# A change to a kernel

A Trainium2 kernel in Tile. Each change is traced through the code before it is run; then its result is given, and at the end why.

## The inputs

From the reference program:

~~~python
D_MODEL = 1024
BATCH = 1
SEQ = 1024
DEPTH = 2
CHUNK = 64
RMS_EPS = 1e-6
M_HEADS = 4
M_HEAD_DIM = D_MODEL // 4
M_WIDTH = M_HEADS * M_HEAD_DIM
CONV_K = 4
P_GROUPS = 4
P_WINDOWS = (2, 4, 8, 16)
P_GROUP_DIM = D_MODEL // 4
P_WIDTH = P_GROUPS * P_GROUP_DIM
A_IN = 3 * M_WIDTH + 2 * M_HEADS + 2 * P_WIDTH
A_OUT_IN = M_WIDTH + P_WIDTH
C_HEADS = 8
QK_NOPE = 128
QK_ROPE = 64
QK_HEAD = QK_NOPE + QK_ROPE
V_HEAD = 128
Q_LORA = 384
KV_LORA = 256
C_WIDTH = C_HEADS * V_HEAD
C_IN = Q_LORA + KV_LORA + QK_ROPE + C_WIDTH
ROPE_THETA = 10000.0
Q_BLOCK = 128
N_A = (DEPTH + 1) // 2
N_C = DEPTH // 2
kernel_name = 'hybrid_mlstm_pool_mla_stream'
_drawn_inputs = setup_inputs
def setup_inputs(seed: int = 0) -> dict:
    key = jax.random.key(seed)
    ks = list(jax.random.split(key, 32))
    f32 = jnp.float32
    def normal(shape, scale):
        return jax.random.normal(ks.pop(), shape, f32) * scale
    def gain(shape):
        return 1.0 + normal(shape, 0.02)
    x = normal((BATCH, SEQ, D_MODEL), 1.0)
    offsets = jax.random.randint(ks.pop(), (BATCH, 1), 0, 64) * CHUNK
    positions = (offsets + jnp.arange(SEQ)[None, :]).astype(jnp.int32)
    a_b_if = jnp.concatenate([normal((N_A, M_HEADS), 0.1),
                              jnp.linspace(3.0, 6.0, M_HEADS)[None, :] + normal((N_A, M_HEADS), 0.1)], axis=-1)
    return {
        'x': x,
        'positions': positions,
        'a_norm_g': gain((N_A, D_MODEL)),
        'a_w_in': normal((N_A, D_MODEL, A_IN), D_MODEL ** -0.5),
        'a_b_if': a_b_if,
        'a_conv_w': normal((N_A, CONV_K, M_WIDTH), CONV_K ** -0.5),
        'a_conv_b': normal((N_A, M_WIDTH), 0.02),
        'a_w_q': normal((N_A, M_HEADS, M_HEAD_DIM, M_HEAD_DIM), M_HEAD_DIM ** -0.5),
        'a_w_k': normal((N_A, M_HEADS, M_HEAD_DIM, M_HEAD_DIM), M_HEAD_DIM ** -0.5),
        'a_w_v': normal((N_A, M_HEADS, M_HEAD_DIM, M_HEAD_DIM), M_HEAD_DIM ** -0.5),
        'a_head_norm_g': gain((N_A, M_WIDTH)),
        'a_skip': gain((N_A, M_WIDTH)),
        'a_pool_w': normal((N_A, P_GROUPS, P_GROUP_DIM, P_GROUP_DIM), P_GROUP_DIM ** -0.5),
        'a_pool_scale': 1.0 + normal((N_A, P_WIDTH), 0.1),
        'a_w_out': normal((N_A, A_OUT_IN, D_MODEL), A_OUT_IN ** -0.5),
        'c_norm_g': gain((N_C, D_MODEL)),
        'c_w_in': normal((N_C, D_MODEL, C_IN), D_MODEL ** -0.5),
        'c_q_norm_g': gain((N_C, Q_LORA)),
        'c_kv_norm_g': gain((N_C, KV_LORA)),
        'c_w_uq': normal((N_C, Q_LORA, C_HEADS * QK_HEAD), Q_LORA ** -0.5),
        'c_w_ukv': normal((N_C, KV_LORA, C_HEADS * (QK_NOPE + V_HEAD)), KV_LORA ** -0.5),
        'c_qn_g': gain((N_C, QK_HEAD)),
        'c_kn_g': gain((N_C, QK_HEAD)),
        'c_w_out': normal((N_C, C_WIDTH, D_MODEL), C_WIDTH ** -0.5),
    }
def setup_inputs(seed=0):
    import zlib
    import numpy as np
    out = dict(_drawn_inputs(seed))
    spreads = {}
    factors = {'a_norm_g': 3.109,
     'a_conv_b': 4.9,
     'a_head_norm_g': 8.0,
     'a_skip': 8.0,
     'c_norm_g': 8.0,
     'c_q_norm_g': 8.0,
     'c_kv_norm_g': 8.0,
     'c_qn_g': 8.0,
     'c_kn_g': 8.0}
    for name, (base, spread) in spreads.items():
        noise = np.random.default_rng([zlib.crc32(name.encode()), seed]).standard_normal(out[name].shape)
        drawn = base * np.exp(spread * noise) if base else spread * noise
        out[name] = __import__('jax').numpy.asarray(drawn.astype(out[name].dtype))
    for name, factor in factors.items():
        out[name] = (out[name] * factor).astype(out[name].dtype)
    return out
~~~

## The kernel

This version passes the check below. Parts that the changes do not touch are left out, as marked.

~~~python
import numpy as np
from contextlib import ExitStack
import concourse.bacc as bacc
import concourse.bass as bass
import concourse.tile as tile
from concourse import mybir
from concourse.bass_utils import run_bass_kernel_spmd
from concourse.masks import make_identity
F32 = mybir.dt.float32
F32R = mybir.dt.float32r
I32 = mybir.dt.int32
AF = mybir.ActivationFunctionType
ALU = mybir.AluOpType
PSUM = bass.MemoryType.PSUM
DRAM = bass.MemoryType.DRAM
AX = mybir.AxisListType
P = 128
S = 1024
D = 1024
NT = S // P
KD = D // P
HALF = 512
EPS = 1e-6
M_HEADS = 4
HD = 256
# ... lines 26 to 28 left out
ROPE = 64
QKH = NOPE + ROPE
QL = 384
KVL = 256
QL_T = QL // P
KVL_T = KVL // P
A_XM, A_OM, A_GATE, A_ZM, A_XP, A_ZP = 0, 1024, 2048, 2056, 3080, 4104
C_CQ, C_CKV, C_KPE, C_Z = 0, QL, QL + KVL, QL + KVL + ROPE
# ... lines 37 to 41 left out
OUT_AHEAD = 3
PAD = 15
TRI = (0, 512, 896, 1152, 1280)
# ... lines 45 to 52 left out
    for _ in range(n):
# ... lines 54 to 64 left out
def hybrid(tc, ins, consts, out, dbg=None):
    nc = tc.nc
    ctx = ExitStack()
    with ctx:
        _hybrid(ctx, tc, nc, ins, consts, out, dbg)
def _hybrid(ctx, tc, nc, ins, consts, out, dbg):
    V, A, G, T, SY = nc.vector, nc.scalar, nc.gpsimd, nc.tensor, nc.sync
    x_in = ins["x"][0]
    out_d = out[0]
    def pool(name, bufs=1, **kw):
        return tc.tile_pool(name=name, bufs=bufs, reuse_waits="tile", **kw)
    cp = ctx.enter_context(tc.tile_pool(name="const", bufs=1))
    dp = ctx.enter_context(tc.tile_pool(name="dram", bufs=1, space=DRAM))
    pmm = ctx.enter_context(tc.tile_pool(name="pmm", bufs=5, space=PSUM))
    ptr = ctx.enter_context(tc.tile_pool(name="ptr", bufs=3, space=PSUM))
    y_d = dp.tile([2 * D, S], F32, name="y_d")
# ... lines 81 to 92 stand in the diff
    def add_rows(name, ap, n):
        nonlocal at
        pieces.append((at, n, ap))
        col[name] = at
        at += n
    add_rows("conv_w", ins["a_conv_w"][0].rearrange("c (k p) -> (c k) p", p=P), 32)
    add_rows("conv_b", ins["a_conv_b"].rearrange("o (k p) -> (o k) p", p=P), 8)
    add_rows("head_g", ins["a_head_norm_g"].rearrange("o (k p) -> (o k) p", p=P), 8)
    add_rows("skip", ins["a_skip"].rearrange("o (k p) -> (o k) p", p=P), 8)
    add_rows("pool_s", ins["a_pool_scale"].rearrange("o (k p) -> (o k) p", p=P), 8)
    add_rows("c_norm_g", ins["c_norm_g"].rearrange("o (k p) -> (o k) p", p=P), 8)
    add_rows("q_norm_g", ins["c_q_norm_g"].rearrange("o (k p) -> (o k) p", p=P), QL_T)
    add_rows("kv_norm_g", ins["c_kv_norm_g"].rearrange("o (k p) -> (o k) p", p=P), KVL_T)
    add_rows("qn_g", ins["c_qn_g"][:, 0:NOPE], 1)
# ... lines 107 to 119 left out
    def split(hi, lo, src, hi_eng="pool"):
        if hi_eng == "pool":
            i = G.tensor_scalar(hi, src, 1.0, 1.0, ALU.mult, ALU.mult)
        elif hi_eng == "act":
            i = A.copy(hi, src)
        else:
            i = V.tensor_copy(hi, src)
        return i, V.tensor_tensor(lo, src, hi.bitcast(F32), ALU.subtract)
    def split_scaled(hi, lo, src, scale):
        A.activation(hi, src, AF.Copy if isinstance(scale, float) else AF.Identity, scale=scale)
        V.scalar_tensor_tensor(lo, src, scale, hi.bitcast(F32), ALU.mult, ALU.subtract)
    def split_psum(hi, lo, src):
        A.copy(hi, src)
        V.tensor_tensor(lo, src, hi.bitcast(F32), ALU.subtract)
    def mm3(acc, terms, start=True, stop=True):
        n = len(terms)
        for i, ((lh, ll), (rh, rl)) in enumerate(terms):
            T.matmul(acc, lh, rh, start=start and i == 0, stop=False)
            T.matmul(acc, lh, rl, start=False, stop=False)
            T.matmul(acc, ll, rh, start=False, stop=stop and i == n - 1)
    wpool = {}
    def wload(shape, src, hi_eng="pool", own=None, into=None):
        n = int(np.prod(shape[1:]))
        queue = wpool.get("queue", SY)
        wp, WN, nst, nsp = wpool["now"] if own is None else own
        sp_, nst = wpool.get("stage", (wp, nst)) if own is None else (wp, nst)
        st = sp_.tile([P, WN], F32, name="w_st", tag="w_st", bufs=nst)
        if into is not None:
            flat = "p k n -> p (k n)"
            queue.dma_start(st[:, :n].rearrange("p (k n) -> p k n", n=shape[2]), src)
            split(into[0][:].rearrange(flat), into[1][:].rearrange(flat), st[:, :n], hi_eng)
            return into
        hi = wp.tile([P, WN], F32R, name="w_hi", tag="w_hi", bufs=nsp)
        lo = wp.tile([P, WN], F32R, name="w_lo", tag="w_lo", bufs=nsp)
        if len(shape) == 3:
            sv = st[:, :n].rearrange("p (k n) -> p k n", n=shape[2])
            hv = hi[:, :n].rearrange("p (k n) -> p k n", n=shape[2])
            lv = lo[:, :n].rearrange("p (k n) -> p k n", n=shape[2])
        else:
            sv, hv, lv = st[:, :n], hi[:, :n], lo[:, :n]
        queue.dma_start(sv, src)
        insts = split(hi[:, :n], lo[:, :n], st[:, :n], hi_eng)
        if wpool.pop("behind", None):
            for i in insts:
                tc.keep_in_program_order(i)
        return hv, lv
    def rstd_of(dst, ssq, n):
        V.tensor_scalar(dst, ssq, 1.0 / n, EPS, ALU.mult, ALU.add)
        shape = list(dst.shape)
        G.tensor_tensor(dst, dst, mhalf[:shape[0], 0:1].to_broadcast(shape), ALU.pow)
    mhalf = cp.tile([P, 1], F32, name="mhalf")
    V.memset(mhalf[:], -0.5)
    w_in = ins["a_w_in"][0]
    wctx = ExitStack()
    wpool["now"] = (wctx.enter_context(pool("weights")), 4 * (HD + 8), 2, 3)
# ... lines 175 to 182 stand in the diff
    bs = hp.tile([P, NT, 4], F32, name="bs", bufs=1)
    wst = hp.tile([P, 4, 4], F32, name="wst", bufs=1)
    wint = hp.tile([P, 4, 4], F32, name="wint", bufs=1)
    pcorr = hp.tile([P, 4, 16], F32, name="pcorr", bufs=1)
    vones = hp.tile([P, 2], F32, name="vones", bufs=1)
    vzero = hp.tile([P, 2], F32, name="vzero", bufs=1)
    def om_weights(h, parts=(0, 1)):
        width = HD + (8 if h == M_HEADS - 1 else 0)
        c0 = A_OM + h * HD
        res = []
        for kk in parts:
            wh, wl = wload([P, 4, width], w_in[kk * 512:(kk + 1) * 512, c0:c0 + width].rearrange("(k p) n -> p k n", p=P))
            res += [(wh[:, k, :], wl[:, k, :]) for k in range(4)]
# ... lines 196 to 204 stand in the diff
    def new_sig():
        sig = hp.tile([P, NT, HD], F32, name="sig", tag="sig", bufs=1)
# ... lines 207 to 217 stand in the diff
            A.activation(sq[:], xts[j][:], AF.Square, accum_out=rs[:])
            rstd_of(rs[:], rs[:], D)
            return rs
        def x_scale(j, rs):
            V.scalar_tensor_tensor(xts[j][:], xts[j][:], rs[:], gbc[:], ALU.mult, ALU.mult)
# ... lines 223 to 232 stand in the diff
        V.memset(vones[:, 0:1], 1.0)
# ... lines 234 to 265 stand in the diff
        for _ in range(n):
            if next(gen, gen) is gen:
                return
    def y_store(row0, half, src):
        SY.dma_start(y_d[row0:row0 + P, half * HALF:(half + 1) * HALF], src)
    def xm_pieces(h, xm, ws=(None, None)):
        for f in range(2):
            x0 = xm[f]
            V.memset(x0[:, PAD - 3:PAD], 0.0)
            def use(half, ps):
# ... lines 276 to 285 stand in the diff
            A.activation(acc, xm[f][:, t0 + PAD:t0 + PAD + HALF], AF.Identity,
                         bias=gcol("conv_b", ft), scale=gcol("conv_w", 3 * 8 + ft))
            for tap in range(3):
                V.scalar_tensor_tensor(acc, xm[f][:, t0 + PAD - 3 + tap:t0 + PAD - 3 + tap + HALF], gcol("conv_w", tap * 8 + ft),
# ... lines 290 to 351 stand in the diff
            return t[0:p, at:at + n]
        def small(n=NT):
            return area(0, n * 4).rearrange("p (n h) -> p n h", h=4)
        a1, a2, a3, lf = small(), small(), small(), small()
        V.scalar_tensor_tensor(a1[:], f_v, -1.0, f_v, ALU.mult, ALU.max)
        A.activation(a1[:], a1[:], AF.Exp, scale=-1.0)
        V.tensor_scalar(a2[:], a1[:], 1.0, None, ALU.add)
        A.activation(a3[:], a2[:], AF.Ln)
        V.scalar_tensor_tensor(a1[:], a2[:], -1.0, a1[:], ALU.add, ALU.subtract)
        V.reciprocal(a2[:], a2[:])
        V.tensor_tensor(a1[:], a1[:], a2[:], ALU.mult)
        V.tensor_tensor(a3[:], a3[:], a1[:], ALU.subtract)
        V.scalar_tensor_tensor(lf[:], f_v, 0.0, a3[:], ALU.min, ALU.subtract)
# ... lines 365 to 370 left out
        ps = ptr.tile([P, 512], F32, name="g_ps", tag="tr")
# ... lines 372 to 410 left out
        for i in range(NT):
# ... lines 412 to 415 left out
            dst = rr[:, :, c, TRI[ii] // P:TRI[ii + 1] // P].rearrange("p h j -> p j h")
            V.tensor_tensor(dst, a1[:, 0:n, :], r[:, i:i + n, :], ALU.add)
        pq = ptr.tile([P, 512], F32, name="g_pq", tag="tr")
        T.transpose(pq[0:80, 0:P], rr[:].rearrange("p h c n -> p (h c n)"), ident[:])
        rrow = area(1, P, 80)
        V.tensor_copy(rrow[:], pq[0:80, 0:P])
        SY.dma_start(rr_d[:].rearrange("h c (n p) -> (h c n) p", p=P), rrow[:])
        for i in range(4):
            V.tensor_tensor(a1[:, i, :], base[:, 4, :], base[:, i, :], ALU.subtract)
            V.tensor_tensor(a2[:, i, :], base[:, 4 + i, :], base[:, 4, :], ALU.subtract)
        V.tensor_tensor(a1[:, 0:4, :], a1[:, 0:4, :], bs[:, 0:4, :], ALU.add)
        mb = carry[:, 4, :].unsqueeze(1).broadcast_to([P, 4, 4])
        V.tensor_tensor(a1[:, 0:4, :], a1[:, 0:4, :], mb, ALU.subtract)
        A.activation(wst[:], a1[:, 0:4, :], AF.Exp)
# ... lines 430 to 456 stand in the diff
            vl = hb.tile([P, 4, HD + 2], F32R, name="vl", tag="vl", bufs=1)
            V.tensor_copy(vh[:, :, HD:HD + 2], vones[:].unsqueeze(1).broadcast_to([P, 4, 2]))
            V.tensor_copy(vl[:, :, HD:HD + 2], vzero[:].unsqueeze(1).broadcast_to([P, 4, 2]))
            self.vh, self.vl = vh, vl
            for jj in range(2):
                ps = pmm.tile([P, 512], F32, name="v_ps", tag="mm")
                for j2 in range(2):
                    js = slice((2 * jj + j2) * P, (2 * jj + j2 + 1) * P)
                    mm3(ps[:, j2 * HD:(j2 + 1) * HD],
                        [((xh[:, k, js], xl[:, k, js]), (wv[0][:, k, :], wv[1][:, k, :])) for k in range(2)])
                pv = ps[:].rearrange("p (j d) -> p j d", d=HD)
                split_psum(vh[:, 2 * jj:2 * jj + 2, 0:HD], vl[:, 2 * jj:2 * jj + 2, 0:HD], pv)
                yield
        def q(self, ws):
# ... lines 471 to 473 left out
            for f in range(2):
                fs = slice(f * P, (f + 1) * P)
# ... lines 476 to 478 left out
        def decay(self):
            h, c, rb = self.h, self.c, self.rb
            for i in range(4):
                tr = slice(TRI[i], TRI[i + 1])
# ... lines 483 to 485 left out
        def scores(self):
            rb, kh, kl, qh, ql = self.rb, self.kh, self.kl, self.qh, self.ql
            self.sh = sh = hb.tile([P, TRI[4]], F32R, name="sh", tag="sh", bufs=1)
            self.sl = sl_ = hb.tile([P, TRI[4]], F32R, name="sl", tag="sl", bufs=1)
            for i in range(4):
                n = HALF - i * P
                ks = slice(i * P, (i + 1) * P)
                tr = slice(TRI[i], TRI[i + 1])
# ... lines 494 to 497 left out
        def update(self):
            h, xc, vh, vl = self.h, self.xc, self.vh, self.vl
# ... lines 500 to 511 left out
            for i in range(4):
                for f, acc in enumerate((acc0, acc1)):
                    fs = slice(f * P, (f + 1) * P)
# ... lines 515 to 518 left out
        def outputs(self, sig):
            h, c, sh, sl_, vh, vl, qh, ql = self.h, self.c, self.sh, self.sl, self.vh, self.vl, self.qh, self.ql
            self.hs = hs = hb.tile([P, 4, HD], F32, name="hs", tag="hs", bufs=1)
            ssq = hb.tile([P, 4], F32, name="h_ssq", tag="h_ssq", bufs=2)
            for j in range(4):
# ... lines 524 to 526 left out
                for i in range(j + 1):
                    o = TRI[i] + (j - i) * P
                    terms.append(((sh[:, o:o + P], sl_[:, o:o + P]), (vh[:, i, :], vl[:, i, :])))
                mm3(ps[:, 0:HD + 2], terms)
                num = ps
                if self.state is not None:
                    sth, stl = self.state
                    pi = ptr.tile([P, 512], F32, name="i_ps", tag="tr")
                    js = slice(j * P, (j + 1) * P)
                    mm3(pi[:, 0:HD + 2], [((qh[:, k, js], ql[:, k, js]), (sth[:, k, :], stl[:, k, :])) for k in range(2)])
                    num = hb.tile([P, HD + 2], F32, name="num", tag="num", bufs=1)
                    A.activation(num[:], pi[:, 0:HD + 2], AF.Copy, scale=wint[:, j, h:h + 1])
                    V.tensor_tensor(num[:], ps[:, 0:HD + 2], num[:], ALU.add)
                den = num[:, HD:HD + 1]
                dn = hb.tile([P, 1], F32, name="dn", tag="dn", bufs=4)
                V.scalar_tensor_tensor(dn[:], den, -1.0, emt[:, tj, h:h + 1], ALU.mult, ALU.max)
# ... lines 543 to 550 stand in the diff
            rstd_of(rs[:], ssq[:], HD)
            for j in range(4):
                V.tensor_scalar(hs[:, j, :], hs[:, j, :], rs[:, j:j + 1], None, ALU.mult)
        def turn(self, xc):
            h, hs = self.h, self.hs
            for f in range(2):
                pt = ptr.tile([P, 512], F32, name="hT_ps", tag="tr")
                for j in range(4):
                    T.transpose(pt[:, j * P:(j + 1) * P], hs[:, j, f * P:(f + 1) * P], ident[:])
                V.scalar_tensor_tensor(xc[:, f, :], pt[:], gcol("head_g", 2 * h + f), xc[:, f, :], ALU.mult, ALU.add)
    def skip_scale(h, xc):
        for f in range(2):
            A.activation(xc[:, f, :], xc[:, f, :], AF.Copy, scale=gcol("skip", 2 * h + f))
    def head_w(name, h):
        return wload([P, 2, HD], ins[name][0, h].rearrange("(k p) n -> p k n", p=P))
    def qk_weights(h, res):
        wt = []
        for name in ("a_w_q", "a_w_k"):
            wp, WN, nst, nsp = wpool["now"]
            st = wp.tile([P, WN], F32, name="w_st", tag="w_st", bufs=nst)
            sv = st[:, 0:2 * HD].rearrange("p (k n) -> p k n", n=HD)
            SY.dma_start(sv, ins[name][0, h].rearrange("(k p) n -> p k n", p=P))
            hi = wp.tile([P, WN], F32R, name="w_hi", tag="w_hi", bufs=nsp)
            lo = wp.tile([P, WN], F32R, name="w_lo", tag="w_lo", bufs=nsp)
            ps = ptr.tile([P, 512], F32, name="wT_ps", tag="tr")
            for d in range(2):
                for k in range(2):
                    T.transpose(ps[:, d * HD + k * P:d * HD + (k + 1) * P], sv[:, k, d * P:(d + 1) * P], ident[:])
            split_psum(hi[:, 0:2 * HD], lo[:, 0:2 * HD], ps[:])
            wt.append([t[:, 0:2 * HD].rearrange("p (k n) -> p k n", n=HD) for t in (hi, lo)])
        yield
        (qh, ql), (kh, kl) = wt
        ah = hb.tile([P, 2, HD], F32R, name="ah", tag="ah", bufs=1)
        al = hb.tile([P, 2, HD], F32R, name="al", tag="al", bufs=1)
        ps = pmm.tile([P, 512], F32, name="a_ps", tag="mm")
        for f in range(2):
            fs = slice(f * P, (f + 1) * P)
            mm3(ps[:, f * HD:(f + 1) * HD], [((qh[:, d, fs], ql[:, d, fs]), (kh[:, d, :], kl[:, d, :])) for d in range(2)])
# ... lines 589 to 636 stand in the diff
        c1.split_c(xc1)
        run(c1.v(x_1, wv))
# ... lines 639 to 670 stand in the diff
        kp = order[4 * (inner - 1) + c]
        return y_d[kp * 256:(kp + 1) * 256, (2 - row) * HALF:(3 - row) * HALF].rearrange("(k p) t -> p k t", p=P)
    def w_src(inner, colb, c):
        kp = order[4 * (inner - 1) + c]
        return w_out[kp * 256:(kp + 1) * 256, (colb - 1) * HALF:colb * HALF].rearrange("(k p) n -> p k n", p=P)
    def fetch(pl, tag, bufs, src, n=2 * HALF):
        st = pl.tile([P, n], F32, name="o_" + tag, tag=tag, bufs=bufs)
        tc.keep_in_program_order(SY.dma_start(st[:, 0:2 * HALF].rearrange("p (k n) -> p k n", n=HALF), src))
        return st[:, 0:2 * HALF]
    def pair(t):
        return t.rearrange("p (k n) -> p k n", n=HALF)
    def operand(pl, tags, bufs, src, n=2 * HALF):
        hi = pl.tile([P, n], F32R, name=tags[0], tag=tags[0], bufs=bufs)
        lo = pl.tile([P, n], F32R, name=tags[1], tag=tags[1], bufs=bufs)
# ... lines 685 to 688 left out
    def b_op(src):
        wp, WN, nst, nsp = wpool["now"]
        return operand(wp, ("w_hi", "w_lo"), nsp, src, WN)
    def early(src):
        wp, WN, nst, nsp = wpool["now"]
        return fetch(wp, "w_st", nst, src, WN)
    L, R = slice(0, HALF), slice(HALF, D)
    def banks(n):
        kinds = [(pmm, "mm")] * 4 if n % 2 == 0 else [(pmm, "mm")] + [(ptr, "tr")] * 3
        return [bank.tile([P, 512], F32, name="o_ps", tag=tag) for bank, tag in kinds]
    def chunk_mm(pss, ao, bo, c, js=range(4)):
        for j in js:
            sl = slice(j * P, (j + 1) * P)
            mm3(pss[j][:], [((ao[0][:, k, sl], ao[1][:, k, sl]), (bo[0][:, k, :], bo[1][:, k, :])) for k in range(2)],
# ... lines 703 to 719 stand in the diff
    tctx = ExitStack()
    tp_ = tctx.enter_context(pool("sums_b"))
    x1t = [op.tile([P, D], F32, name="x1t", tag="x1t", bufs=8) for _ in range(NT)]
    S1, S2, T1, T2 = {}, {}, {}, {}
    ST, TMP = 6, 3
    def stage(src):
        return fetch(sp, "st", ST, src)
    def tmp():
        return sp.tile([P, 2 * HALF], F32, name="o_tmp", tag="tmp", bufs=4)[:]
# ... lines 729 to 742 left out
    def sums(n, c):
        if (n, c) in ops:
            return
        if n == 1:
            a_, b_ = raw[n, c] = tmp(), tmp()
# ... lines 748 to 758 left out
        elif n == 4:
            a_, w21 = raw[n, c]
# ... lines 761 to 766 left out
    def evict(n, j, ps):
        r1, r2 = x1t[4 + j], x1t[j]
        if n == 0:
            A.copy(r1[:, L], ps)
        elif n == 1:
            A.copy(r2[:, L], ps)
        elif n == 2:
            A.copy(r2[:, R], ps)
        elif n == 3:
            tt(r1[:, R], ps, r1[:, L], ALU.add)
            tt(r2[:, L], r1[:, R], r2[:, L], ALU.add)
            tt(r1[:, R], r1[:, R], r2[:, R], ALU.add)
            tt(r2[:, R], r2[:, L], r2[:, R], ALU.add)
            G.dma_start(r2[:], x_in[j * P:(j + 1) * P, :], accum_op=ALU.add)
        elif n == 4:
            tt(r2[:, L], r2[:, L], ps, ALU.subtract)
            G.dma_start(r1[:], x_in[(4 + j) * P:(5 + j) * P, :], accum_op=ALU.add)
        elif n == 5:
            tt(r1[:, L], ps, r1[:, L], ALU.add)
        else:
            tt(r1[:, R], ps, r1[:, R], ALU.add)
    def norm_stats(tp, srcs):
        ssq = tp.tile([P, 4], F32, name="nt_ssq", tag="nt_ssq", bufs=4)
        for j, xt in enumerate(srcs):
# ... lines 791 to 795 left out
        for j, xt in enumerate(srcs):
# ... lines 797 to 802 left out
            ps = ptr.tile([P, 512], F32, name="nt_ps", tag="tr")
# ... lines 804 to 853 left out
    pl = banks(6)
# ... lines 855 to 863 left out
    CW = C_Z // 2
# ... lines 865 to 867 left out
    def u_weights(c0):
        ws = []
        for k0 in range(0, KD, 3):
            kn = min(3, KD - k0)
            wh, wl = wload([P, kn, CW], w_c[k0 * P:(k0 + kn) * P, c0:c0 + CW].rearrange("(k p) n -> p k n", p=P))
            ws += [(wh[:, k, :], wl[:, k, :]) for k in range(kn)]
        return ws
    def u_tiles(c0, ws, js):
        for j in js:
            sl = slice(j * P, (j + 1) * P)
            ps = pmm.tile([P, 512], F32, name="u_ps", tag="mm")
            mm3(ps[:, 0:CW], [((x1h[:, k, sl], x1l[:, k, sl]), ws[k]) for k in range(KD)])
            A.copy(u[:, j, c0:c0 + CW], ps[:, 0:CW])
    ws = u_weights(0)
    u_tiles(0, ws, range(0, 4))
    x1_turn(1)
    octx.close()
    lc = ctx.enter_context(pool("lc", side="right"))
    cqh = lc.tile([P, QL_T, S], F32R, name="cqh", tag="cqh", bufs=1)
# ... lines 887 to 892 stand in the diff
    cgq = lc.tile([P, NT, ROPE], F32, name="cgq")
    sgq = lc.tile([P, NT, ROPE], F32, name="sgq")
    RH = ROPE // 2
    def rope(rp, src, cg, sg, n, eng):
        shape = [P, n, ROPE]
        ra = rp.tile(shape, F32, name="rope_a", tag=f"rope_a{n}", bufs=1 if n == NT else 2)
        rb = rp.tile(shape, F32, name="rope_b", tag=f"rope_b{n}", bufs=1 if n == NT else 2)
        eng.tensor_tensor(ra[:], src, cg, ALU.mult)
        eng.tensor_tensor(rb[:], src, sg, ALU.mult)
        eng.tensor_tensor(ra[:, :, 0:RH], ra[:, :, 0:RH], rb[:, :, RH:ROPE], ALU.subtract)
        eng.tensor_tensor(ra[:, :, RH:ROPE], ra[:, :, RH:ROPE], rb[:, :, 0:RH], ALU.add)
        return ra
    def rope_tables(rp, cgk, sgk):
# ... lines 906 to 909 left out
        pp = ptr.tile([P, 512], F32, name="pos_ps", tag="tr")
# ... lines 911 to 937 left out
        for k, part in ((k2, unit[0]), (k1, big[3]), (k1, big[4]), (k2, unit[1]), (k1, big[5]), (k1, big[6]),
                        (k2, unit[2]), (k1, big[7]), (k2, unit[3]), (k1, big[8])):
# ... lines 940 to 961 left out
        for c0, n in ((C_CQ, QL), (C_CKV, KVL)):
# ... lines 963 to 973 left out
        for c0, n, gname, dh, dl in ((C_CQ, QL, "q_norm_g", cqh, cql), (C_CKV, KVL, "kv_norm_g", ckh, ckl)):
# ... lines 975 to 980 left out
        wh, wl = wload([P, KD, P], w_c[:, C_Z + h * P:C_Z + (h + 1) * P].rearrange("(k p) n -> p k n", p=P))
        for half in range(2):
# ... lines 983 to 991 left out
    ws = u_weights(CW)
# ... lines 993 to 1000 left out
        sq = cin.tile([P, ROPE], F32, name="kpe_sq", tag="kpe_sq", bufs=2)
# ... lines 1002 to 1011 left out
    for src, dst in ((krh, kroh), (krl, krol)):
        for half in range(2):
# ... lines 1014 to 1023 left out
        wh, wl = wload([P, KVL_T, 2 * P], w_ukv[:, h * 2 * P:(h + 1) * 2 * P].rearrange("(k p) n -> p k n", p=P), own=wkv_own)
        knh = kvp.tile([P, S], F32R, name="knh", tag="knh", bufs=2)
        knl = kvp.tile([P, S], F32R, name="knl", tag="knl", bufs=2)
        vh = kvp.tile([P, NT, P], F32R, name="vh2", tag="vh2", bufs=2)
        vl = kvp.tile([P, NT, P], F32R, name="vl2", tag="vl2", bufs=2)
        rkb = kvp.tile([P, S], F32, name="rkb", tag="rkb", bufs=1)
        res += [knh, knl, vh, vl, rkb]
        ssq = kvp.tile([P, NT], F32, name="k_ssq", tag="k_ssq", bufs=2)
# ... lines 1032 to 1051 left out
        for half in range(2):
# ... lines 1053 to 1058 left out
        ps = ptr.tile([P, 512], F32, name="rk_ps", tag="tr")
# ... lines 1060 to 1180 left out
        later, after = [], []
# ... lines 1182 to 1292 left out
def kernel(**inputs):
    nc = bacc.Bacc("TRN2", target_bir_lowering=False, num_devices=1)
    arrays, ins, consts = {}, {}, {}
# ... lines 1296 to 1298 left out
        ins[name] = nc.dram_tensor(f"in_{name}_dram", a.shape, mybir.dt.from_np(a.dtype), kind="ExternalInput").ap()
    for name, a in _consts().items():
        arrays[f"const_{name}_dram"] = a
        consts[name] = nc.dram_tensor(f"const_{name}_dram", a.shape, mybir.dt.from_np(a.dtype), kind="ExternalInput").ap()
# ... lines 1303 to 1307 left out
~~~

## The check

Each version is built for the chip and then run in the instruction-level simulator with its race detector on. The run must end, and the outputs must be finite and agree with the reference within bounds. A version can fail by a data race, a semaphore race, a deadlock, NaN or inf, wrong values, a read of memory that it has not written, or a refusal by the build. The simulator fills memory that was never written with NaN and refuses most reads of bytes that still belong to an earlier tile. Tile gives a tile its slot at its first write; tiles of one tag take their slots in the order in which the code first writes them, while other ready work may be reordered; a deadlock over slots is found when the kernel is built. The race detector takes semaphore waits and drains, with what follows from them, as order. Queue order serves between TensorE's matmuls and transposes, except in the row-tile case below; on another engine it does not order a compute instruction's write after an earlier compute instruction's read, whatever the distance. It also counts as data races, when nothing orders them, two engines on one PSUM bank and 32-partition quadrant, reads included; two matmuls from different row tiles of one tiling mode into one bank and quadrant; and two Pool instructions in which different Q7 cores both read or both write the same 16 partitions, the cores being counted from each operand's start partition. A wait on an engine's compute instruction covers its earlier compute instructions. Most reads of SBUF or PSUM bytes last written under another tensor's name are refused, padding included.

## Change 1, to the kernel above

~~~diff
--- before.py
+++ after.py
@@ -81,12 +81,11 @@
     x1_d = dp.tile([S, D], F32, name="x1_d")
     rr_d = dp.tile([M_HEADS, 2, TRI[4]], F32, name="rr_d")
     z_d = dp.tile([D, S], F32, name="z_d")
+    zs_d = dp.tile([D, S], F32, name="zs_d")
     oz_d = dp.tile([D, S], F32, name="oz_d")
     rk_d = dp.tile([C_HEADS, S], F32, name="rk_d")
     ident = cp.tile([P, P], F32, name="ident")
     make_identity(nc, ident)
-    identr = cp.tile([P, P], F32R, name="identr")
-    V.tensor_copy(identr[:], ident[:])
     col = {}
     at = 0
     pieces = []
@@ -175,8 +174,19 @@
     xctx = ExitStack()
     hp = xctx.enter_context(pool("heads"))
     xp_ = xctx.enter_context(pool("xnT"))
-    xnh = xp_.tile([P, KD, S], F32R, name="xnh")
-    xnl = xp_.tile([P, KD, S], F32R, name="xnl")
+    def block(pl, name):
+        return tuple(pl.tile([P, 4, HALF], F32R, name=name + part, bufs=1) for part in ("h", "l"))
+    XB = {(r, c): block(xp_, f"x{r}{c}") for r in range(2) for c in range(2)}
+    sctx_ = ExitStack()
+    xs_ = sctx_.enter_context(pool("xsums", side="right"))
+    XS = [block(xs_, f"xs{i}") for i in range(4)]
+    def x_half(half, k):
+        b = XB[half, k // 4]
+        return b[0][:, k % 4, :], b[1][:, k % 4, :]
+    def x_tile(j, k):
+        b, sl = XB[j // 4, k // 4], slice((j % 4) * P, (j % 4 + 1) * P)
+        return b[0][:, k % 4, sl], b[1][:, k % 4, sl]
+    ph = {}
     gt = hp.tile([P, NT, 8], F32, name="gt", bufs=1)
     bif = hp.tile([P, 8], F32, name="bif", bufs=1)
     emt = hp.tile([P, NT, 4], F32, name="emt", bufs=1)
@@ -196,9 +206,8 @@
         return res
     def om_tile(h, sig, ws, j):
         width = HD + (8 if h == M_HEADS - 1 else 0)
-        sl = slice(j * P, (j + 1) * P)
         ps = pmm.tile([P, 512], F32, name="om_ps", tag="mm")
-        mm3(ps[:, 0:width], [((xnh[:, k, sl], xnl[:, k, sl]), ws[k]) for k in range(KD)])
+        mm3(ps[:, 0:width], [(x_tile(j, k), ws[k]) for k in range(KD)])
         A.activation(sig[:, j, :], ps[:, 0:HD], AF.Sigmoid)
         if width > HD:
             V.tensor_tensor(gt[:, j, :], ps[:, HD:width], bif[:], ALU.add)
@@ -207,11 +216,11 @@
         return sig
     with pool("xload") as tp:
         gbc = tp.tile([P, D], F32, name="gbc", bufs=1)
-        xts = []
+        xts = {}
         def load_x(j):
-            xt = tp.tile([P, D], F32, name="x_t", tag="x_t", bufs=8)
+            xt = tp.tile([P, D], F32, name="x_t", tag="x_t", bufs=5)
             SY.dma_start(xt[:], x_in[j * P:(j + 1) * P, :])
-            xts.append(xt)
+            xts[j] = xt
         def x_stats(j):
             rs = tp.tile([P, 1], F32, name="x_rs", tag="x_rs", bufs=4)
             sq = tp.tile([P, D], F32, name="x_sq", tag="x_sq", bufs=1)
@@ -223,10 +232,10 @@
         load_x(0)
         SY.dma_start(gbc[:], ins["a_norm_g"].to_broadcast([P, D]))
         x_scale(0, x_stats(0))
-        load_x(1)
+        load_x(4)
         ws = om_weights(M_HEADS - 1, (0,))
         ws += om_weights(M_HEADS - 1, (1,))
-        for j in range(2, NT):
+        for j in (1, 5, 2):
             load_x(j)
         SY.dma_start(bif[:], ins["a_b_if"].to_broadcast([P, 8]))
         SY.dma_start(pcorr[:].rearrange("p g w -> p (g w)"), consts["pool_corr"].to_broadcast([P, 64]))
@@ -234,32 +243,48 @@
         V.memset(vones[:, 1:2], 0.0)
         V.memset(vzero[:], 0.0)
         sig3 = new_sig()
-        def x_turn(j):
-            xt = xts[j]
-            js = slice(j * P, (j + 1) * P)
-            for k0 in range(0, KD, 4):
-                ps = ptr.tile([P, 512], F32, name="nt_ps", tag="tr")
-                for k in range(4):
-                    T.transpose(ps[:, k * P:(k + 1) * P], xt[:, (k0 + k) * P:(k0 + k + 1) * P], ident[:])
-                split_psum(xnh[:, k0:k0 + 4, js], xnl[:, k0:k0 + 4, js], ps[:].rearrange("p (k t) -> p k t", t=P))
-        x_scale(1, x_stats(1))
-        for j in range(NT):
-            if j + 2 < NT:
-                x_scale(j + 2, x_stats(j + 2))
-            x_turn(j)
-            if j > 0:
-                om_tile(M_HEADS - 1, sig3, ws, j - 1)
-            if j == 5:
+        def x_turn(p):
+            ts_ = slice(p * P, (p + 1) * P)
+            v = {}
+            for r in range(2):
+                for c in range(2):
+                    bank, tag = (pmm, "mm") if r and c else (ptr, "tr")
+                    ps = bank.tile([P, 512], F32, name="nt_ps", tag=tag)
+                    for k in range(4):
+                        T.transpose(ps[:, k * P:(k + 1) * P], xts[p + 4 * r][:, (4 * c + k) * P:(4 * c + k + 1) * P], ident[:])
+                    v[r, c] = ps[:].rearrange("p (k t) -> p k t", t=P)
+                    split_psum(XB[r, c][0][:, :, ts_], XB[r, c][1][:, :, ts_], v[r, c])
+            tmp_ = [hp.tile([P, PAD + S], F32, name="xsum", tag="px", bufs=2) for _ in range(2)]
+            s_ = [t[:, i * HALF:(i + 1) * HALF].rearrange("p (k t) -> p k t", t=P) for t in tmp_ for i in range(2)]
+            A.copy(s_[0], v[0, 0])
+            V.tensor_tensor(s_[2], v[1, 0], s_[0], ALU.subtract)
+            V.tensor_tensor(s_[0], v[0, 1], s_[0], ALU.add)
+            V.tensor_tensor(s_[1], s_[0], v[1, 0], ALU.subtract)
+            V.tensor_tensor(s_[3], v[1, 1], s_[1], ALU.subtract)
+            for i in range(4):
+                split(XS[i][0][:, :, ts_], XS[i][1][:, :, ts_], s_[i], "act")
+        x_scale(4, x_stats(4))
+        for p in range(4):
+            for j in (p + 1, p + 5):
+                if p < 3:
+                    if j not in xts:
+                        load_x(j)
+                    x_scale(j, x_stats(j))
+            x_turn(p)
+            if p > 0:
+                for j in (p - 1, p + 3):
+                    om_tile(M_HEADS - 1, sig3, ws, j)
+            if p == 2:
                 load_columns(tp)
-        om_tile(M_HEADS - 1, sig3, ws, NT - 1)
+        for j in (3, 7):
+            om_tile(M_HEADS - 1, sig3, ws, j)
     def feat_w(c0):
         return wload([P, KD, P], w_in[:, c0:c0 + P].rearrange("(k p) n -> p k n", p=P))
     def feat_pieces(c0, use, w=None):
         wh, wl = w or feat_w(c0)
         for half in range(2):
-            sl = slice(half * HALF, (half + 1) * HALF)
             ps = pmm.tile([P, 512], F32, name="fp_ps", tag="mm")
-            mm3(ps[:], [((wh[:, k, :], wl[:, k, :]), (xnh[:, k, sl], xnl[:, k, sl])) for k in range(KD)])
+            mm3(ps[:], [((wh[:, k, :], wl[:, k, :]), x_half(half, k)) for k in range(KD)])
             use(half, ps)
             yield
     def run(gen, n=10 ** 6):
@@ -276,10 +301,10 @@
                 A.copy(x0[:, PAD + half * HALF:PAD + (half + 1) * HALF], ps[:])
             yield from feat_pieces(A_XM + h * HD + f * P, use, ws[f])
     def new_xm():
-        return [hp.tile([P, PAD + S], F32, name="xm", tag="px", bufs=3) for _ in range(2)]
+        return [hp.tile([P, PAD + S], F32, name="xm", tag="px", bufs=2) for _ in range(2)]
     def conv(h, c, xm):
         t0 = c * HALF
-        xc = hp.tile([P, 2, HALF], F32, name="xc", tag="xc", bufs=2)
+        xc = ph["now"].tile([P, 2, HALF], F32, name="xc", tag="xc", bufs=4)
         for f in range(2):
             ft = 2 * h + f
             acc = xc[:, f, :]
@@ -290,62 +315,116 @@
                                        acc, ALU.mult, ALU.add)
             A.activation(acc, acc, AF.Silu)
         return xc
-    def xp_pieces(g, x0s):
+    def seven(c0, loc, done):
+        pp = ph["now"]
+        wp, WN, nst, nsp = wpool["now"]
+        N = 4 * 2 * P
+        def raw(kk):
+            st = wp.tile([P, WN], F32, name="w_st", tag="w_st", bufs=nst)
+            v = st[:, 0:N].rearrange("p (k n) -> p k n", n=2 * P)
+            SY.dma_start(v, w_in[kk * 512:(kk + 1) * 512, c0:c0 + 2 * P].rearrange("(k p) n -> p k n", p=P))
+            return v
+        def operands(src, n=2 * P):
+            hi = wp.tile([P, WN], F32R, name="w_hi", tag="w_hi", bufs=nsp)
+            lo = wp.tile([P, WN], F32R, name="w_lo", tag="w_lo", bufs=nsp)
+            hv, lv = (t[:, 0:4 * n].rearrange("p (k n) -> p k n", n=n) for t in (hi, lo))
+            split(hv, lv, src, "act")
+            return hv, lv
+        def product(w, f, x):
+            ps = pmm.tile([P, 512], F32, name="w7_ps", tag="mm")
+            fs = slice(f * P, (f + 1) * P)
+            mm3(ps[:], [((w[0][:, k, fs], w[1][:, k, fs]), (x[0][:, k, :], x[1][:, k, :])) for k in range(4)])
+            return ps[:]
+        def tt(o, a_, b_, op_):
+            V.tensor_tensor(o, a_, b_, op_)
+        F0, F1 = slice(0, P), slice(P, 2 * P)
+        r1, r2 = raw(0), raw(1)
+        ta, tb = (pp.tile([P, 4, 2 * P], F32, name=n_, tag=n_, bufs=1) for n_ in ("ta", "tb"))
+        od = operands(r1[:, :, F0], P)
+        tt(ta[:, :, F0], r1[:, :, F1], r1[:, :, F0], ALU.subtract)
+        tt(tb[:, :, F0], r2[:, :, F1], ta[:, :, F0], ALU.subtract)
+        tt(tb[:, :, F1], tb[:, :, F0], r2[:, :, F0], ALU.subtract)
+        oc = operands(tb[:])
+        tt(ta[:, :, F1], r2[:, :, F1], r1[:, :, F1], ALU.subtract)
+        ob = operands(ta[:])
+        A.copy(loc(0, 1), product(od, 0, XB[1, 0]))
+        yield
+        tt(loc(1, 1), product(oc, 0, XS[1]), loc(0, 1), ALU.add)
+        yield
+        tt(loc(0, 0), product(ob, 1, XS[2]), loc(1, 1), ALU.add)
+        yield
+        ps = product(ob, 0, XS[0])
+        tt(loc(1, 0), ps, loc(0, 0), ALU.add)
+        done(1, 0)
+        tt(loc(1, 1), ps, loc(1, 1), ALU.add)
+        yield
+        oa = operands(r2)
+        tt(loc(0, 0), loc(0, 0), product(oc, 1, XB[0, 1]), ALU.subtract)
+        done(0, 0)
+        yield
+        tt(loc(1, 1), product(oa, 1, XS[3]), loc(1, 1), ALU.add)
+        done(1, 1)
+        yield
+        tt(loc(0, 1), product(oa, 0, XB[1, 1]), loc(0, 1), ALU.add)
+        done(0, 1)
+        yield
+    def xp_unit(g, x0s):
         for f in range(2):
-            x0 = hp.tile([P, PAD + S], F32, name="px", tag="px", bufs=3)
+            x0 = hp.tile([P, PAD + S], F32, name="px", tag="px", bufs=2)
             G.memset(x0[:, 0:PAD], 0.0)
             x0s.append(x0)
-            def use(half, ps):
-                A.copy(x0[:, PAD + half * HALF:PAD + (half + 1) * HALF], ps[:])
-            yield from feat_pieces(A_XP + g * HD + f * P, use)
+        return seven(A_XP + g * HD, lambda f, half: x0s[f][:, PAD + half * HALF:PAD + (half + 1) * HALF], lambda f, half: None)
+    def gate_unit(c0, zs, then):
+        for f in range(2):
+            for half in range(2):
+                zs[f, half] = ph["now"].tile([P, HALF], F32, name="zp", tag="z", bufs=4)
+        def done(f, half):
+            A.activation(zs[f, half][:], zs[f, half][:], AF.Silu)
+            then(f, half, zs[f, half][:])
+        return seven(c0, lambda f, half: zs[f, half][:], done)
     def windows(g, x0s, half):
         w = WINDOWS[g]
-        mh = hb.tile([P, 2, HALF], F32R, name="mh", tag="xh", bufs=2)
-        ml = hb.tile([P, 2, HALF], F32R, name="ml", tag="xl", bufs=2)
+        mh = ph["now"].tile([P, 2, HALF], F32R, name="mh", tag="mh", bufs=1)
+        ml = ph["now"].tile([P, 2, HALF], F32R, name="ml", tag="ml", bufs=1)
         for f in range(2):
             x0 = x0s[f][:, half * HALF:half * HALF + PAD + HALF]
             src, at, step = x0, 0, 1
             while step < w:
-                dst = hp.tile([P, PAD + HALF], F32, name="pa", tag="pa", bufs=2)
+                dst = ph["now"].tile([P, PAD + HALF], F32, name="pa", tag="pa", bufs=2)
                 G.tensor_tensor(dst[:, at + step:], src[:, at + step:], src[:, at:PAD + HALF - step], ALU.add)
                 src, at, step = dst, at + step, 2 * step
             mean = src[:, PAD:]
             if half == 0:
                 V.tensor_tensor(mean[:, 0:16], mean[:, 0:16], pcorr[:, g, :], ALU.mult)
             V.scalar_tensor_tensor(mean, mean, 1.0 / w, x0[:, PAD:], ALU.mult, ALU.subtract)
-            split(mh[:, f, :], ml[:, f, :], mean)
+            split(mh[:, f, :], ml[:, f, :], mean, "act")
         return mh, ml
-    def zp_pieces(g, f, zs):
-        def use(half, ps):
-            z = hp.tile([P, HALF], F32, name="zp", tag="z", bufs=3)
-            A.activation(z[:], ps[:], AF.Silu)
-            zs.append(z)
-        yield from feat_pieces(A_ZP + g * HD + f * P, use)
-    def pool_out(g, f, wg, mixes, zs):
-        fs = slice(f * P, (f + 1) * P)
-        for half in range(2):
-            mh, ml = mixes[half]
-            ps = pmm.tile([P, 512], F32, name="pool_ps", tag="mm")
+    def pool_out(g, half, wg, mix, zs):
+        mh, ml = mix
+        for f in range(2):
+            fs = slice(f * P, (f + 1) * P)
+            ps = ptr.tile([P, 512], F32, name="pool_ps", tag="tr")
             mm3(ps[:], [((wg[0][:, k, fs], wg[1][:, k, fs]), (mh[:, k, :], ml[:, k, :])) for k in range(2)])
-            z = zs[half]
+            z = zs[f, half]
             V.scalar_tensor_tensor(z[:], ps[:], gcol("pool_s", 2 * g + f), z[:], ALU.mult, ALU.mult)
             y_store(D + g * HD + f * P, half, z[:])
-    def zm_pieces(h, xcs, ws=(None, None)):
-        for f in range(2):
-            def use(c, ps):
-                z = hp.tile([P, HALF], F32, name="z", tag="z", bufs=3)
-                A.activation(z[:], ps[:], AF.Silu)
-                y = xcs[c][:, f, :]
-                V.tensor_tensor(y, y, z[:], ALU.mult)
-                y_store(h * HD + f * P, c, y)
-            yield from feat_pieces(A_ZM + h * HD + f * P, use, ws[f])
+    def z_times(h, f, c, xcs, z):
+        y = xcs[c][:, f, :]
+        V.tensor_tensor(y, y, z, ALU.mult)
+        y_store(h * HD + f * P, c, y)
+    def zm_pieces(h, f, use, w=None):
+        def evict(c, ps):
+            z = ph["now"].tile([P, HALF], F32, name="z", tag="z", bufs=3)
+            A.activation(z[:], ps[:], AF.Silu)
+            use(c, z[:])
+        return feat_pieces(A_ZM + h * HD + f * P, evict, w)
     def gate_math():
         flat = "p j h -> p (j h)"
         i_v = gt[:, :, 0:4]
         f_v = gt[:, :, 4:8]
         scratch = []
         for _ in range(3):
-            scratch.append([hp.tile([P, HALF], F32, name="z", tag="z", bufs=3), 0])
+            scratch.append([ph["now"].tile([P, HALF], F32, name="z", tag="z", bufs=4), 0])
         def area(i, n, p=P):
             t, at = scratch[i]
             scratch[i][1] = at + n
@@ -430,27 +509,58 @@
         V.tensor_tensor(a2[:, 0:4, :], a2[:, 0:4, :], r[:, 4:8, :], ALU.add)
         V.tensor_tensor(a2[:, 0:4, :], a2[:, 0:4, :], mb, ALU.add)
         A.activation(wint[:], a2[:, 0:4, :], AF.Exp)
-    wxm = []
-    for f in range(2):
-        wpool["behind"] = True
-        wxm.append(feat_w(A_XM + (M_HEADS - 1) * HD + f * P))
+    pctx = ExitStack()
+    ph["now"] = pctx.enter_context(pool("pooling"))
     gate_math()
+    F = {}
+    def front(h):
+        xm = new_xm()
+        yield from xm_pieces(h, xm)
+        xc0 = conv(h, 0, xm)
+        x_0 = split_x([t[:, PAD:PAD + HALF] for t in xm])
+        xc1 = conv(h, 1, xm)
+        x_1 = split_x([t[:, PAD + HALF:PAD + S] for t in xm])
+        F[h] = xc0, xc1, x_0, x_1
+        yield
+    def store_z(h):
+        return lambda f, half, z: SY.dma_start(zs_d[h * HD + f * P:h * HD + (f + 1) * P, half * HALF:(half + 1) * HALF], z)
+    first = front(M_HEADS - 1)
+    for g in reversed(range(M_HEADS)):
+        x0s, zs = [], {}
+        run(xp_unit(g, x0s))
+        mix = windows(g, x0s, 0)
+        if g > 0:
+            run(gate_unit(A_ZM + g * HD, {}, store_z(g)))
+        zp = gate_unit(A_ZP + g * HD, zs, lambda f, half, z: None)
+        run(zp)
+        wg = wload([P, 2, HD], ins["a_pool_w"][0, g].rearrange("(k p) n -> p k n", p=P), "act")
+        if g == 0:
+            run(first, 2)
+        pool_out(g, 0, wg, mix, zs)
+        mix = windows(g, x0s, 1)
+        if g == 0:
+            run(first, 2)
+        pool_out(g, 1, wg, mix, zs)
+    pctx.close()
+    sctx_.close()
+    pctx = ExitStack()
+    ph["now"] = pctx.enter_context(pool("memory"))
     bctx = ExitStack()
     hb = bctx.enter_context(pool("mlstm", side="right"))
+    def split_x(srcs, tags=("xh", "xl"), bufs=2):
+        xh = hb.tile([P, 2, HALF], F32R, name="xh", tag=tags[0], bufs=bufs)
+        xl = hb.tile([P, 2, HALF], F32R, name="xl", tag=tags[1], bufs=bufs)
+        for f in range(2):
+            split(xh[:, f, :], xl[:, f, :], srcs[f])
+        return xh, xl
     class Chunk:
         def __init__(self, h, c, state):
             self.h, self.c, self.state = h, c, state
             self.rb = hb.tile([P, TRI[4]], F32, name="rb", tag="rb", bufs=1)
             SY.dma_start(self.rb[:], rr_d[h:h + 1, c, :].to_broadcast([P, TRI[4]]))
-        def split_x(self, srcs, tags=("xh", "xl"), bufs=2):
-            xh = hb.tile([P, 2, HALF], F32R, name="xh", tag=tags[0], bufs=bufs)
-            xl = hb.tile([P, 2, HALF], F32R, name="xl", tag=tags[1], bufs=bufs)
-            for f in range(2):
-                split(xh[:, f, :], xl[:, f, :], srcs[f])
-            return xh, xl
         def split_c(self, xc):
             self.xc = xc
-            self.kh, self.kl = self.split_x([xc[:, f, :] for f in range(2)], ("kh", "kl"), 1)
+            self.kh, self.kl = split_x([xc[:, f, :] for f in range(2)], ("kh", "kl"), 1)
         def v(self, xhl, wv):
             xh, xl = xhl
             vh = hb.tile([P, 4, HD + 2], F32R, name="vh", tag="vh", bufs=1)
@@ -543,8 +653,7 @@
                 V.scalar_tensor_tensor(dn[:], den, 1.0, dn[:], ALU.mult, ALU.max)
                 V.reciprocal(dn[:], dn[:])
                 V.scalar_tensor_tensor(hs[:, j, :], num[:, 0:HD], dn[:], sig[:, tj, :], ALU.mult, ALU.mult)
-                sq = hb.tile([P, HD], F32, name="h_sq", tag="h_sq", bufs=1)
-                A.activation(sq[:], hs[:, j, :], AF.Square, accum_out=ssq[:, j:j + 1])
+                A.activation(self.rb[:, 0:HD], hs[:, j, :], AF.Square, accum_out=ssq[:, j:j + 1])
                 if j == 1:
                     yield
             rs = hb.tile([P, 4], F32, name="h_rs", tag="h_rs", bufs=2)
@@ -589,48 +698,49 @@
         flat = "p k n -> p (k n)"
         split_scaled(ah[:].rearrange(flat), al[:].rearrange(flat), ps[:], HD ** -0.5)
         res += [ah, al]
+    def om_pieces(h, sig):
+        ws = om_weights(h)
+        for j in range(NT):
+            om_tile(h, sig, ws, j)
+            yield
+    run(first)
     for h in reversed(range(M_HEADS)):
-        g = h
-        x0s = []
-        fill = xp_pieces(g, x0s)
-        xm = new_xm()
-        run(xm_pieces(h, xm, wxm if h == M_HEADS - 1 else (None, None)))
-        xc0 = conv(h, 0, xm)
-        c0 = Chunk(h, 0, None)
-        x_0 = c0.split_x([t[:, PAD:PAD + HALF] for t in xm])
-        xc1 = conv(h, 1, xm)
-        x_1 = c0.split_x([t[:, PAD + HALF:PAD + S] for t in xm])
+        xc0, xc1, x_0, x_1 = F.pop(h)
         if h == M_HEADS - 1:
-            sig = sig3
-            run(fill, 2)
+            sig, fill = sig3, iter(())
         else:
             sig = new_sig()
-            ws = om_weights(h)
-            for j in range(NT):
-                om_tile(h, sig, ws, j)
-        wv = head_w("a_w_v", h)
+            fill = om_pieces(h, sig)
+        held = []
+        if h:
+            ahead = front(h - 1)
+        else:
+            ahead = zm_pieces(0, 0, lambda c, z: held.append((c, z)))
+        c0 = Chunk(h, 0, None)
+        run(fill, 2)
         wa = []
         qk = qk_weights(h, wa)
         run(qk, 1)
-        v0 = c0.v(x_0, wv)
+        run(fill, 2)
+        v0 = c0.v(x_0, head_w("a_w_v", h))
         run(v0, 1)
         run(qk)
         run(v0)
         c0.split_c(xc0)
         c0.q(wa)
         c0.decay()
-        run(fill, 1)
+        run(fill, 2)
         c0.scores()
-        run(fill, 1)
+        run(fill)
         upd = c0.update()
         run(upd, 1)
         skip_scale(h, xc0)
         out0 = c0.outputs(sig)
         run(out0, 1)
-        run(fill, 1)
+        if h:
+            run(ahead, 1)
         run(upd)
         run(out0)
-        run(fill)
         wv = head_w("a_w_v", h)
         c1 = Chunk(h, 1, c0.after)
         c1.decay()
@@ -639,32 +749,29 @@
         c1.q(wa)
         skip_scale(h, xc1)
         c0.turn(xc0)
-        wg = wload([P, 2, HD], ins["a_pool_w"][0, g].rearrange("(k p) n -> p k n", p=P))
-        mixes = [windows(g, x0s, half) for half in range(2)]
-        zs = []
-        zp = zp_pieces(g, 0, zs)
-        run(zp, 1)
+        run(ahead, 1)
         c1.scores()
-        run(zp)
+        run(ahead, 1)
         out1 = c1.outputs(sig)
         run(out1, 1)
-        zs1 = []
-        zp = zp_pieces(g, 1, zs1)
-        run(zp, 1)
+        run(ahead)
         run(out1)
-        pool_out(g, 0, wg, mixes, zs)
-        run(zp)
-        pool_out(g, 1, wg, mixes, zs1)
         c1.turn(xc1)
-        if h > 0:
-            run(zm_pieces(h, (xc0, xc1)))
+        if h:
+            for f in range(2):
+                for c in range(2):
+                    z = ph["now"].tile([P, HALF], F32, name="z", tag="z", bufs=3)
+                    SY.dma_start(z[:], zs_d[h * HD + f * P:h * HD + (f + 1) * P, c * HALF:(c + 1) * HALF])
+                    z_times(h, f, c, (xc0, xc1), z[:])
+        for c, z in held:
+            z_times(0, 0, c, (xc0, xc1), z)
     bctx.close()
     w_out = ins["a_w_out"][0]
     octx = ExitStack()
     op = octx.enter_context(pool("aout", side="right"))
     actx = ExitStack()
     aop = actx.enter_context(pool("aops", side="right"))
-    order = [v for h in reversed(range(M_HEADS)) for v in (4 + h, h)]
+    order = list(reversed(range(2 * M_HEADS)))
     NC = 4
     AB, BB = 4, 3
     def y_src(inner, row, c):
@@ -703,17 +810,18 @@
                 start=c == 0, stop=c == NC - 1)
     def tt(o, a_, b_, op_):
         V.tensor_tensor(o, a_, b_, op_)
-    wz = [feat_w(A_ZM + f * P) for f in range(2)]
+    wz = feat_w(A_ZM + P)
     ops, raw = {}, {}
     raw1 = [(fetch(op, "x1t", 8, y_src(1, 1, c)), fetch(op, "x1t", 8, w_src(1, 1, c))) for c in range(NC)]
     a1 = [a_op(r[0]) for r in raw1]
     ops[0, 0] = (a1[0], b_op(raw1[0][1]))
-    zm0 = zm_pieces(0, (xc0, xc1), wz)
-    run(zm0, 2)
+    zm0 = zm_pieces(0, 1, lambda c, z: z_times(0, 1, c, (xc0, xc1), z), wz)
+    run(zm0, 1)
     ops[0, 1] = (a1[1], b_op(raw1[1][1]))
     run(zm0)
     for c in range(2, NC):
         raw[0, c] = a1[c], raw1[c][1]
+    pctx.close()
     xctx.close()
     sctx = ExitStack()
     sp = sctx.enter_context(pool("sums"))
@@ -887,6 +995,8 @@
     cql = lc.tile([P, QL_T, S], F32R, name="cql", tag="cql", bufs=1)
     ckh = lc.tile([P, KVL_T, S], F32R, name="ckh", tag="ckh", bufs=1)
     ckl = lc.tile([P, KVL_T, S], F32R, name="ckl", tag="ckl", bufs=1)
+    identr = lc.tile([P, P], F32R, name="identr")
+    V.tensor_copy(identr[:], ident[:])
     kroh = lc.tile([P, S], F32R, name="kroh", tag="kroh", bufs=1)
     krol = lc.tile([P, S], F32R, name="krol", tag="krol", bufs=1)
     sskpe = lc.tile([P, NT], F32, name="sskpe")
~~~

### Trace

1. Hunks in order.
 - DRAM `zs_d` is added; `identr` leaves `cp` and is made later in `lc`.
 - `xnh`/`xnl` become blocks `XB`; sums `XS` sit in a right-side pool.
 - `om_tile` and `feat_pieces` read `XB`.
 - `x_t` goes to 5 buffers, loads are paired (p, p+4), and `x_turn` also forms `XS` through two `px` tiles and four PSUM tiles.
 - `px` goes 3→2; `xc` moves to `ph["now"]` with 4 buffers.
 - `seven` computes the xp, zp and most zm products with seven block products.
 - The pooling phase moves before the heads; `front(h)` is a generator.
 - `split_x` becomes free-standing; the square scratch becomes `self.rb`.
 - The head loop interleaves `om_pieces` and `front(h-1)`.
 - `order` becomes 7..0; only one zm weight remains at the tail.

2. Algebra of `seven`. Let w00,w01 be the halves of r1, w10,w11 those of r2, and x_rc the `XB` blocks. `x_turn` gives s2=x10-x00, s0=x00+x01, s1=s0-x10, s3=x11-s1. The weights give ta=(w01-w00, w11-w01), tb=(w11-w01+w00, that minus w10).
 - loc(0,1)=w00·x10; loc(1,1) adds tbF0·s1; loc(0,0) adds taF1·s2; loc(1,0) adds taF0·s0, which equals w01·x00+w11·x01, correct.
 - loc(0,0) minus tbF1·x01 gives w00·x00+w10·x01, correct.
 - loc(1,1) plus taF0·s0 plus w11·s3 gives w01·x10+w11·x11; loc(0,1) plus w10·x11 is complete.
 `done` applies Silu in place only after the last use of each location. Values close.

3. Are `x_turn` operands legal? Each V instruction has at most one PSUM input: `V.tensor_tensor(s_[2], v[1, 0], s_[0], ...)`, then `s_[0]` is overwritten after that read. Three `tr` tiles fill `ptr` and one `mm` tile is taken; all four are freed by instructions that need no further PSUM. Two `px` tiles of 1039 columns hold four 512 slices. x loads: `load_x(0)`, 4, 1, 5, 2 make five; 6, 3 and 7 reuse slots of tiles already turned. Closes.

4. SBUF in the pooling phase, per partition: weights 2×4224+6×4224=33792; heads about 17504 (sig 8192, px 2×4160, small ones 992); XB and XS 131072; pooling: ta,tb 8192, z 8192, mh,ml 8192, pa 4224, total 28800. The sum is 211168 bytes against about 208 KiB, leaving about 1,700 for constants. `ident` is 512 and the printed `add_rows` columns, one fp32 per row, need a few hundred; other constants are left out. Tight, not shown to overflow.

5. px with 2 slots at g=0: `run(first, 2)` writes xm[0] before `windows(g, x0s, 1)` reads x0s. Can the slot be freed? The half-1 windows use `pa`, `mh`, `ml`, and `pool_out(g, 0)` uses `ptr` and z. None of these tags is claimed by `front`, so they may run while the memset of xm[0] waits. Weight tiles wg, xm0, xm1 make three of three. The four `run(first, ...)` yields end before `conv`, so `conv` and `split_x` first run under the memory pool with `hb` defined. Closes.

6. `order`: inner 1 now reads kp 7..4, all pool rows, stored in the pooling phase; `y_src` and `w_src` use the same list. Head 0 falls to inner 2, whose fetches are not among `raw1`. `held` keeps two z tiles of three. `zs_d` rows for heads 3..1 are stored under `if g > 0` and read under `if h`. The pool closes are in stack order. Closes.

7. `self.rb[:, 0:HD]` as scratch: `rb` feeds decay and scores, which precede `outputs`; Tile orders the write after those reads. Uses of `identr` are left out, so nothing is concluded.

8. Weight slots in the head loop. `wpool["now"] = (..., 4 * (HD + 8), 2, 3)`: three `w_hi` and three `w_lo`. For h=3, `fill` is `iter(())`: q, k and wv take three. That head can proceed.

9. For h=2, `fill = om_pieces(h, sig)`. The first step calls `om_weights(h)`, two `wload`s, thus two `w_hi` slots. Every `om_tile` uses all eight entries, `[(x_tile(j, k), ws[k]) for k in range(KD)]`, so both stay live until j=7. `run(fill, 2)` gives j=0,1. Then `run(qk, 1)` asks for two more `w_hi`: q takes the third slot and k has none.

10. Which release can serve k? The q tile is read by the a_ps product with `(kh[:, d, :], kl[:, d, :])`, which needs k itself. The om tiles are released by om_tile j=7. So k needs j=2..7 to run early. j=2,3 come next in code and can run.

11. Can j=4..7 overtake? Each takes `pmm.tile(..., tag="mm")`. Between j=3 and j=4 the code writes `v_ps` (`run(v0, 1)`), `a_ps` (`run(qk)`) and the second `v_ps`, all tag mm. Tiles of one tag are first written in code order, so j=4 must follow `v_ps` and `a_ps`.
 - `a_ps` needs k.
 - `v_ps` needs `head_w("a_w_v", h)`, whose `w_hi` claim comes after k's.
 The cycle is: k waits for an om slot, om waits for j=7, j=4..7 wait behind `v_ps`/`a_ps`, and those wait for wv and k. Five free mm banks do not help, as the order blocks, not the count.

12. Did the earlier code hold more than three? It ran all `om_tile`s before `wv` and `qk_weights`, leaving exactly wv, q and k. The new interleaving raises the demand to five: two om, q, k, wv. The printed lines show no change of the 3 before this loop.

13. Weighing: the algebra, PSUM use, px reuse and store order close; SBUF is tight but not shown to overflow. The slot cycle at h=2 holds on every schedule that keeps tag order and would be found when the kernel is built. The forecast is a deadlock over `w_hi`/`w_lo` slots, with a small chance that the mm order is looser than stated.

Verdict before the run: it deadlocks (chance of passing: 17 in 100).

### Result

The version deadlocked.

~~~text
DeadlockException: Deadlock detected!
Tile xh_3903 (needed by I-3905, InstTensorScalarPtr from kernel.py::121) is waiting for a slot of tag 'kh' of pool 'mlstm' (bufs=1); all of that tag's slots are held by xh_3549.
Tile vh_3909 (needed by I-3911, InstTensorCopy from kernel.py::568) is waiting for a slot of tag 'vh' (without tag= or offset=, a tile's tag is its name) of pool 'mlstm' (bufs=1); all of that tag's slots are held by vh_3498.
Tile vl_3910 (needed by I-3912, InstTensorCopy from kernel.py::569) is waiting for a slot of tag 'vl' (without tag= or offset=, a tile's tag is its name) of pool 'mlstm' (bufs=1); all of that tag's slots are held by vl_3499.
Tile xm_4702 (needed by I-4704, InstMemset from kernel.py::299) is waiting for a slot of tag 'px' of pool 'heads' (bufs=2); all of that tag's slots are held by xm_3780, xm_3781.
Tile rb_3893 (needed by I-3894, InstDMACopy from kernel.py::560) is waiting for a slot of tag 'rb' (without tag= or offset=, a tile's tag is its name) of pool 'mlstm' (bufs=1); all of that tag's slots are held by rb_3352.
Tile w_hi_3431 (needed by I-3438, InstTensorCopy from kernel.py::131) is waiting for a slot of tag 'w_hi' (without tag= or offset=, a tile's tag is its name) of pool 'weights' (bufs=3); all of that tag's slots are held by w_hi_3355, w_hi_3361, w_hi_3420.
Tile w_st_3887 (needed by I-3890, InstDMACopy from kernel.py::159) is waiting for a slot of tag 'w_st' (without tag= or offset=, a tile's tag is its name) of pool 'weights' (bufs=2); all of that tag's slots are held by w_st_3492, w_st_3783.
Tile z_4269 (needed by I-4270, InstDMACopy from kernel.py::764) is waiting for a slot of tag 'z' (without tag= or offset=, a tile's tag is its name) of pool 'memory' (bufs=3); all of that tag's slots are held by z_4257, z_4261, z_4265.
Tile kT_ps_3743 (needed by I-3744, InstMatmult from kernel.py::617) is waiting for a slot of tag 'tr' of pool 'ptr' (bufs=3); all of that tag's slots are held by kT_ps_3733, kT_ps_3738, wT_ps_3433.
[cut]
~~~

## Trying a fix

Steps 9 to 11 found this. w_hi_3355 and w_hi_3361 match the two om pieces, w_hi_3420 matches q, and w_hi_3431 is k, still waiting; wT_ps_3433 waits for its split. The other printed lines queue behind this; the message is cut. The om weights must be claimed after a_ps.

~~~diff
--- before.py
+++ after.py
@@ -718,12 +718,11 @@
             ahead = zm_pieces(0, 0, lambda c, z: held.append((c, z)))
         c0 = Chunk(h, 0, None)
-        run(fill, 2)
         wa = []
         qk = qk_weights(h, wa)
         run(qk, 1)
-        run(fill, 2)
         v0 = c0.v(x_0, head_w("a_w_v", h))
         run(v0, 1)
         run(qk)
+        run(fill, 4)
         run(v0)
         c0.split_c(xc0)
~~~

q, k and wv now fill the three slots, and a_ps frees q and k before om_weights claims two. With wv that is again three, and no further weight is claimed until run(fill) ends. Walking px, xc, xh, z and sig in code order finds no second cycle. The risks are a slot in left-out lines, the memory-phase space and the accuracy of seven, none of them checked by a finished run. Chance of passing: 77 in 100.

The patched version passed the check.

The run confirms that claiming the om weights after `run(qk)` cures the deadlock for the check, and that no second fault stops this version; the patched version was not run on a chip. One word of the cause is too strong: "must be claimed after a_ps". Calling `run(fill)` in full before `qk_weights` would also free both om slots. The patch gives up interleaving j=0 to 3 with the q, k and wv loads.

## Why change 1 failed

The deciding rule, as the check states it, is that tiles of one tag are first written in code order. A claim is therefore safe when one of the slots can be freed for it by work that does not wait for that claim, directly or through other work, for its data, in any tag's order or for any other reason. Before the change, the `for j in range(NT)` loop called every `om_tile` before `head_w` and `qk_weights`, so the om slots could be freed without waiting for those loads.

On a chip. The build stops while the instructions are being ordered, so no program exists and nothing reaches a chip.

The trace in hindsight. The forecast was right, by the reported cause. Steps 9 to 11 decided it, and step 12's demand of five against three recounts correctly.

Step 4's 211168 bytes and about 1,700 spare recount, but its constants rest on left-out lines. The patched version keeps those pools and passes, so the space doubt closes. The algebra of step 2 also recounts, and the patched version keeps it. It keeps the px and weight order of step 5 at g=0 as well. Step 7 left the uses of `identr` open because they are not printed; the patched version makes it in the same place.

To carry over. When a block of work becomes a generator interleaved with other weight loads, count the slots of its tag held from its first step to its last. Then check whether its remaining steps need the very load that waits for those slots, or sit, in another tag's write order, behind work that needs it.
